# A change to a kernel

A Trainium2 kernel in Tile for eight cores. Each change is traced through the code before it is run; then its result is given, and at the end why.

## The inputs

From the reference program:

~~~python
D_MODEL = 2048
BATCH = 1
SEQ = 256
DEPTH = 1
N_META = 16
GLA_HEADS = 4
GLA_KDIM = D_MODEL // 2
GLA_VDIM = D_MODEL
GLA_DK = GLA_KDIM // GLA_HEADS
GLA_DV = GLA_VDIM // GLA_HEADS
GLA_GATE_RANK = 16
GLA_GATE_TAU = 16.0
GLA_CHUNK = 64
MLA_HEADS = D_MODEL // 128
MLA_Q_LORA = D_MODEL // 4
MLA_KV_LORA = D_MODEL // 4
MLA_NOPE = 128
MLA_ROPE = 64
MLA_QK = MLA_NOPE + MLA_ROPE
MLA_V = 128
ROPE_THETA = 10000.0
Q_BLOCK = 128
FF_HIDDEN = -(-(8 * D_MODEL) // (3 * 256)) * 256
EPS = 1e-6
IN_SPLITS = (GLA_KDIM, GLA_KDIM, GLA_VDIM, GLA_VDIM, GLA_GATE_RANK,
             MLA_Q_LORA, MLA_KV_LORA, MLA_ROPE, D_MODEL, D_MODEL)
N_IN = sum(IN_SPLITS)
kernel_name = "hybrid_gla_mla_gated_block"
_drawn_inputs = setup_float32
def setup_float32(seed: int = 0) -> dict:
    key = jax.random.key(0)
    ks = jax.random.split(key, 20)
    f32 = jnp.float32
    def nrm(k, shape, fan_in):
        return jax.random.normal(k, shape, f32) * (fan_in ** -0.5)
    def gain(k, shape):
        return 1.0 + 0.02 * jax.random.normal(k, shape, f32)
    return {
        "x": jax.random.normal(ks[0], (BATCH, SEQ, D_MODEL), f32),
        "meta_tokens": jax.random.normal(ks[1], (N_META, D_MODEL), f32),
        "norm1_g": gain(ks[2], (DEPTH, D_MODEL)),
        "w_in": nrm(ks[3], (DEPTH, D_MODEL, N_IN), D_MODEL),
        "gla_gate_w2": nrm(ks[4], (DEPTH, GLA_GATE_RANK, GLA_KDIM), GLA_GATE_RANK),
        "gla_gate_b": 0.1 * jax.random.normal(ks[5], (DEPTH, GLA_KDIM), f32),
        "gla_onorm_g": gain(ks[6], (DEPTH, GLA_DV)),
        "w_branch_a": nrm(ks[7], (DEPTH, GLA_VDIM, D_MODEL), GLA_VDIM),
        "q_a_norm_g": gain(ks[8], (DEPTH, MLA_Q_LORA)),
        "w_uq": nrm(ks[9], (DEPTH, MLA_Q_LORA, MLA_HEADS * MLA_QK), MLA_Q_LORA),
        "kv_a_norm_g": gain(ks[10], (DEPTH, MLA_KV_LORA)),
        "w_ukv": nrm(ks[11], (DEPTH, MLA_KV_LORA, MLA_HEADS * (MLA_NOPE + MLA_V)), MLA_KV_LORA),
        "q_norm_g": gain(ks[12], (DEPTH, MLA_QK)),
        "k_norm_g": gain(ks[13], (DEPTH, MLA_QK)),
        "w_branch_b": nrm(ks[14], (DEPTH, MLA_HEADS * MLA_V, D_MODEL), MLA_HEADS * MLA_V),
        "w_out": nrm(ks[15], (DEPTH, D_MODEL, D_MODEL), D_MODEL),
        "norm2_g": gain(ks[16], (DEPTH, D_MODEL)),
        "w_gate_up": nrm(ks[17], (DEPTH, D_MODEL, 2 * FF_HIDDEN), D_MODEL),
        "w_down": nrm(ks[18], (DEPTH, FF_HIDDEN, D_MODEL), FF_HIDDEN),
    }
def setup_float32(seed=0):
    import zlib
    import numpy as np
    out = dict(_drawn_inputs(seed))
    spreads = {}
    factors = {'norm1_g': 3.769,
     'gla_gate_b': 3.622,
     'gla_onorm_g': 7.954,
     'q_a_norm_g': 8.0,
     'kv_a_norm_g': 8.0,
     'q_norm_g': 8.0,
     'k_norm_g': 8.0,
     'norm2_g': 13.071}
    for name, (base, spread) in spreads.items():
        noise = np.random.default_rng([zlib.crc32(name.encode()), seed]).standard_normal(out[name].shape)
        drawn = base * np.exp(spread * noise) if base else spread * noise
        out[name] = __import__('jax').numpy.asarray(drawn.astype(out[name].dtype))
    for name, factor in factors.items():
        out[name] = (out[name] * factor).astype(out[name].dtype)
    return out
def setup_inputs():
    return {k: jnp.asarray(v).astype(jnp.bfloat16) for k, v in setup_float32(0).items()}
~~~

## The kernel

This version passes the check below.

~~~python
import numpy as np
import ml_dtypes
from concourse import mybir, bass
F32, BF, FH = mybir.dt.float32, mybir.dt.bfloat16, mybir.dt.float16
AF = mybir.ActivationFunctionType
OP = mybir.AluOpType
EPS = 1e-6
ACT_SET = "natural_log_exp_and_others"
ALL = ("core_a", "core_b", "hbm")
L, NM = 272, 16
DEPTH = 4
SILU_SET = "silu_and_others"
def input_shard_spec():
    return {
        "gla_gate_w2": (None, None, ("core_a", "core_b")),
        "gla_gate_b": (None, ("core_a", "core_b")),
        "gla_onorm_g": (None, "hbm"),
        "w_branch_a": (None, None, ALL),
        "w_uq": (None, None, ALL),
        "w_ukv": (None, None, ALL),
        "w_branch_b": (None, None, ALL),
        "w_out": (None, None, ALL),
        "norm2_g": (None, ALL),
        "w_down": (None, None, ALL),
    }
def _consts():
    bf = ml_dtypes.bfloat16
    i = np.arange(128)
    cb = np.zeros((128, 128 * 3 + 514 + 272), np.float32)
    cb[:, 0:128] = np.eye(128)
    cb[:, 128:256] = 1.0
    cb[:, 256:384] = np.where(i[None, :] <= i[:, None], 0.0, -1e30)
    s = np.arange(272)
    t = np.arange(256) + NM
    chunk = lambda p: np.where(p < NM, -1, (p - NM) // 64)
    m = ((s[:, None] <= t[None, :]) & (chunk(s)[:, None] <= chunk(t)[None, :])).astype(np.float32)
    cb[:, 384:640] = m[0:128]
    cb[:, 640:832] = m[128:256, 64:]
    cb[0:16, 832:896] = m[256:272, 192:]
    cb[0:64, 896] = 1.0
    cb[64:128, 897] = 1.0
    ch = np.zeros((128, 400), np.float32)
    ch[:, 384:400] = i[:, None] // 8 == np.arange(16)[None, :]
    ch[:, 0:128] = np.eye(128)
    for j in range(128):
        ch[j % 64, 128 + j] = 1.0
        ch[(j % 64 + 32) % 64, 256 + j] = 1.0
    cf = np.zeros((128, 2 * 272), np.float32)
    inv = 1.0 / (10000.0 ** (np.arange(0, 64, 2, dtype=np.float32) / 64))
    ang = np.arange(L, dtype=np.float32)[None, :] * inv[:, None].astype(np.float32)
    for j in range(128):
        q = j % 64
        cf[j, 0:272] = np.cos(ang[q % 32])
        cf[j, 272:544] = np.sin(ang[q % 32]) * (-1.0 if q < 32 else 1.0)
    cb[:, 898:1170] = 1.0
    cb[:, [898 + p for p in (0, 16, 80, 144, 208)]] = 0.0
    c8 = np.zeros((8, 8, 388), np.float32)
    for c in range(8):
        c8[c, c, 0] = 1.0
        c8[c, 0:4, 1] = 1.0
        c8[c, 4:8, 2] = 1.0
        c8[c, 4:8, 4:132] = 1.0
        c8[c, (c // 2) * 2:(c // 2) * 2 + 2, 132:260] = 1.0
        c8[c, :, 260:388] = 1.0
    cs = np.zeros((8, 128, 2), np.float32)
    cs[0::2] = 1 / 16
    cs[1::2] = (-1 / 16, 1.0)
    return cb.astype(bf), ch.astype(np.float16), cf, c8, cs
def kernel(tc, ins, outs):
    nc = tc.nc
    V, A, P, S, G = nc.vector, nc.scalar, nc.tensor, nc.sync, nc.gpsimd
    out = outs[0]
    cbn, chn, cfn, c8n, csn = _consts()
    cb_d, ch_d = nc.inline_tensor(cbn, name="cb_d"), nc.inline_tensor(chn, name="ch_d")
    cf_d, c8_d = nc.inline_tensor(cfn, name="cf_d"), nc.inline_tensor(c8n.reshape(64, 388), name="c8_d")
    cs_d = nc.inline_tensor(csn.reshape(1024, 2), name="cs_d")
    pid = S.partition_id()
    head = pid // 2
    with (
        tc.sbuf_pool(name="sb", bufs=1) as sb,
        tc.sbuf_pool(name="ar", bufs=1) as ar,
        tc.psum_pool(name="ps", bufs=1) as pp,
        nc.allow_non_contiguous_dma(reason="small column slices"),
        nc.allow_low_precision(reason="bf16 activations"),
        tc.manual_schedule(engines={mybir.EngineType.PE, mybir.EngineType.DVE, mybir.EngineType.Activation,
                                   mybir.EngineType.SP}),
    ):
        def T(name, shape, dt, **kw):
            return sb.tile(shape, dt, name=name, **kw)
        KB = 1024
        base = {"x": 0, "x2": 0, "x3": 0, "w": 24 * KB, "w2": 24 * KB, "v": 44 * KB, "v2": 44 * KB,
                "j": 68 * KB, "h": 72 * KB, "g": 81 * KB, "t": 89 * KB, "t2": 89 * KB}
        pos = dict(base)
        size = {F32: 4, BF: 2, FH: 2}
        def E(reg, name, shape, dt, bufs=1):
            n = int(np.prod(shape[1:])) * size[dt]
            n = (n + 31) // 32 * 32
            t = ar.tile(shape, dt, name=name, offset=pos[reg], bufs=bufs)
            pos[reg] += n * bufs
            return t
        def PS(dt=F32, cols=512):
            return pp.tile([128, cols], dt, name="acc", tag="acc", bufs=8)
        def PT(dt):
            return pp.tile([128, 1024], dt, name="tp", tag="acc", bufs=8)
        def mm(o, l, r, start=True, stop=True):
            P.matmul(o, lhsT=l, rhs=r, start=start, stop=stop, skip_group_check=True)
        A.preload_act_table_set(ACT_SET)
        def rsq(o, i, eps, scale=1.0):
            A.activation(o, i, AF.Ln, bias=eps, scale=scale)
            A.activation(o, o, AF.Exp, scale=-0.5)
        wrm = T("wrm", [128, 512], BF)
        V.memset(wrm[:], 0.0)
        chain = []
        def ld(o, i, depth=DEPTH, after=None):
            d = S.dma_start(out=o, in_=i)
            for dep in ([chain[-depth]] if len(chain) >= depth else []) + ([after] if after else []):
                tc.add_manual_dep(d.ins, dep.name, mybir.DependencyInfo(
                    mybir.DependencyClass.Sync, mybir.DependencyReason.DATA), reason="few loads in flight")
            chain.append(d.ins)
        def ldk(w, v, nk, step=4, depth=DEPTH, after=None):
            for k in range(0, nk, step):
                ld(w[:, k:k + step, :], v[:, k:k + step, :], depth, after)
        xt = [E("x", f"x{t}", [128, 2048], BF) for t in range(2)]
        xm = E("x", "xm", [16, 2048], BF)
        xm8 = T("xm8", [128, 256], BF)
        ch = T("ch", [128, 400], FH)
        cb = T("cb", [128, 1170], BF)
        cf = T("cf", [128, 544], F32)
        c8 = T("c8", [8, 388], F32)
        cs = T("cs", [128, 2], F32)
        grow = T("grow", [32, 128], BF)
        lrow = T("lrow", [8, 128], BF)
        rrow = T("rrow", [2, 64], BF)
        A.dma_start(out=ch[:], in_=ch_d[:, :])
        S.dma_start(out=xm8[:], in_=ins["meta_tokens"][:, :].rearrange("t (c n) -> (t c) n", c=8))
        S.dma_start(out=xm[:], in_=ins["meta_tokens"][:, :])
        for t in range(2):
            for c in range(2):
                S.dma_start(out=xt[t][:, c * 1024:(c + 1) * 1024],
                            in_=ins["x"][0, t * 128:(t + 1) * 128, c * 1024:(c + 1) * 1024])
        A.dma_start(out=grow[0:16, :], in_=ins["norm1_g"][0, :].rearrange("(k p) -> k p", p=128))
        w_in, w_gu = ins["w_in"], ins["w_gate_up"]
        def load_in(reg, name, cols, off, depth=DEPTH):
            w = E(reg, name, [128, 16, cols], BF)
            ldk(w, w_in[0, :, bass.ds(off, cols)].rearrange("(k p) n -> p k n", p=128), 16, 8 if cols < 256 else 4, depth)
            return w
        wl = load_in("w", "wl", 128, pid * 128 + 6160, 4)
        S.dma_start(out=c8[:], in_=c8_d[bass.ds(pid * 8, 8), :])
        S.dma_start(out=cs[:], in_=cs_d[bass.ds(pid * 128, 128), :])
        G.dma_start(out=lrow[0:4, :], in_=ins["q_a_norm_g"][0, :].rearrange("(k p) -> k p", p=128))
        G.dma_start(out=lrow[4:8, :], in_=ins["kv_a_norm_g"][0, :].rearrange("(k p) -> k p", p=128))
        wx = E("x", "wx", [128, 16, 80], BF)
        ld(wx[:, :, 0:64], w_in[0, :, 7184:7248].rearrange("(k p) n -> p k n", p=128), 4)
        ld(wx[:, :, 64:80], w_in[0, :, 6144:6160].rearrange("(k p) n -> p k n", p=128), 4)
        ld(cb[:], cb_d[:, :], 4)
        G.dma_start(out=grow[16:18, :], in_=ins["norm2_g"][0, :].rearrange("(k p) -> k p", p=128))
        G.dma_start(out=grow[18:20, :], in_=ins["gla_gate_b"][0, :].rearrange("(k p) -> k p", p=128))
        G.dma_start(out=grow[20:22, :], in_=ins["gla_onorm_g"][0, :].rearrange("(k p) -> k p", p=128))
        G.dma_start(out=grow[22:23, :], in_=ins["q_norm_g"][0:1, 0:128])
        G.dma_start(out=grow[23:24, :], in_=ins["k_norm_g"][0:1, 0:128])
        G.dma_start(out=rrow[0:1, :], in_=ins["q_norm_g"][0:1, 128:192])
        G.dma_start(out=rrow[1:2, :], in_=ins["k_norm_g"][0:1, 128:192])
        w2 = T("w2", [128, 256], BF)
        G.dma_start(out=w2[64:80, :], in_=ins["gla_gate_w2"][0, :, :])
        wqk = load_in("w", "wqk", 256, (pid % 2) * 1024 + head * 256)
        wuq = T("wuq", [128, 4, 384], BF)
        wukv = T("wukv", [128, 4, 512], BF)
        ldk(wuq, ins["w_uq"][0, :, :].rearrange("(k p) n -> p k n", p=128), 4, 2, 3)
        ld(cf[:], cf_d[:, :], 3)
        ldk(wukv, ins["w_ukv"][0, :, :].rearrange("(k p) n -> p k n", p=128), 4, 2, 3)
        wv = load_in("w", "wv", 256, pid * 256 + 2048)
        wr = load_in("v", "wr", 256, pid * 256 + 4096)
        wza = load_in("v", "wza", 256, pid * 256 + 7248)
        wzb = load_in("v", "wzb", 256, pid * 256 + 9296)
        def load_col(name, key, after=None):
            w = T(name, [128, 16, 256], BF)
            ldk(w, ins[key][0, :, :].rearrange("(k p) n -> p k n", p=128), 16, 4, 3, after)
            return w
        identb, onesb, negm = cb[:, 0:128], cb[:, 128:256], cb[:, 256:384]
        identh, pdup, pswp = ch[:, 0:128], ch[0:64, 128:256], ch[0:64, 256:384]
        cosT, sinT, rst = cf[:, 0:272], cf[:, 272:544], cb[:, 898:1170]
        onehot, sel2, selkv = c8[:, 0:1], c8[:, 1:3], c8[:, 4:132]
        selpair, sel8 = c8[:, 132:260], c8[:, 260:388]
        zg = T("zg", [128, 8, L], FH)
        lsq = T("lsq", [8, L], F32)
        qkg = E("x", "qkg", [128, 8, 2 * L], BF)
        gsq = T("gsq", [8, 256], F32)
        hsq = [T(f"hsq{t}", [8, 128], F32) for t in range(2)]
        sem = {}
        cur = []
        def open_c(recvs):
            cx = tc.collective(replica_groups=[list(range(8))], shared_outs=[r[:] for r in recvs], sems=len(recvs))
            cc = cx.__enter__()
            sem.update({id(r): q for r, q in zip(recvs, cc.sems)})
            cur[:] = [(cx, cc)]
        def close_c():
            cur[0][0].__exit__(None, None, None)
        def gather(dst, src, pat="R p f -> S p R f", key="repeat"):
            s = sem[id(dst)]
            cc = cur[0][1]
            inc = cc.remote_dma_broadcast_einops(dst[:], src, remote_sem=s, **{key: pat})
            cc.wait_inc(s, inc, acquire=[dst[:]])
        def warm(n):
            w = PS()
            for _ in range(n):
                mm(w[:], wrm[:, 0:128], wrm[:])
        open_c([zg, lsq, qkg])
        warm(8)
        gcol = T("gcol", [128, 32], F32)
        stat = T("stat", [128, 8], F32)
        junk = E("j", "junk", [128, 1024], BF)
        dg = E("j", "dg", [128, 272], F32)
        onesf = E("j", "onesf", [128, 128], F32)
        V.memset(onesf[:], 1.0)
        hT = E("h", "hT", [128, 16, L], BF)
        toks = [(xt[0], 128, 16), (xt[1], 128, 144)]
        gb4 = lambda k, m, n: gcol[:, k:k + m].unsqueeze(2).to_broadcast([128, m, n])
        def turn(t, g):
            tp = PS()
            for k in range(4):
                kk = g * 4 + k
                mm(tp[:, k * 128:(k + 1) * 128], toks[t][0][:, kk * 128:(kk + 1) * 128], identh)
            return tp
        def put(t, g, tp):
            V.tensor_tensor(hT[:, g * 4:g * 4 + 4, toks[t][2]:toks[t][2] + 128], tp[:].rearrange("p (k n) -> p k n", k=4),
                            gb4(g * 4, 4, 128), op=OP.mult)
        def squares(t, h):
            A.activation(junk[:], xt[t][:, h * 1024:(h + 1) * 1024], AF.Square,
                         accum_out=stat[:, 2 * t + h:2 * t + h + 1])
        gpid = G.partition_id()
        ghead = gpid // 2
        A.activation(junk[:, 0:256], xm8[:], AF.Square, accum_out=stat[:, 4:5])
        gp = PS()
        mm(gp[:, 0:16], grow[0:16, :], identh[0:16, 0:16])
        V.tensor_copy(gcol[:, 0:16], gp[:, 0:16])
        A.activation(dg[:, 0:16], ch[:, 384:400], AF.Copy, scale=stat[:, 4:5])
        tm = PS()
        for k in range(16):
            mm(tm[:, k * 16:(k + 1) * 16], xm[:, k * 128:(k + 1) * 128], identh[0:16, 0:16])
        V.tensor_tensor(hT[:, :, 0:16], tm[:, 0:256].rearrange("p (k n) -> p k n", k=16), gb4(0, 16, 16), op=OP.mult)
        for t in range(2):
            for h in range(2):
                ga, gb_ = turn(t, 2 * h), turn(t, 2 * h + 1)
                put(t, 2 * h, ga)
                put(t, 2 * h + 1, gb_)
                squares(t, h)
                warm(2)
        for t in range(2):
            A.activation(stat[:, 5 + t:6 + t], stat[:, 2 * t:2 * t + 1], AF.Identity,
                         bias=stat[:, 2 * t + 1:2 * t + 2])
            A.activation(dg[:, 16 + 128 * t:144 + 128 * t], identh, AF.Copy, scale=stat[:, 5 + t:6 + t])
        lrowf = T("lrowf", [8, 128], F32)
        V.tensor_copy(lrowf[:], lrow[:])
        def proj(w, c0, m, n0=0, mid={}):
            ps = PS()
            for k in range(16):
                if k in mid:
                    mid[k]()
                mm(ps[:m, 0:L - n0], w[:, k, c0:c0 + m], hT[:, k, n0:L], k == 0, k == 15)
            return ps
        Bc = T("Bc", [128, L], F32)
        B2 = T("B2", [1, L], F32)
        def scale_row():
            bp = PS()
            mm(bp[:, 0:L], onesf[:], dg[:])
            rsq(Bc[:], bp[:, 0:L], EPS, 1 / 2048)
            V.tensor_tensor(B2[:], Bc[0:1, :], Bc[0:1, :], op=OP.mult)
        lgc = T("lgc", [128, 1], F32)
        def lat_gain():
            lg = PS()
            mm(lg[:, 0:1], lrowf[:], onehot)
            V.tensor_copy(lgc[:], lg[:, 0:1])
        def lat_mid():
            scale_row()
            lat_gain()
        ps = proj(wl, 0, 128, mid={11: lat_mid})
        zl = E("t", "zl", [128, L], FH)
        zsq = E("t", "zsq", [128, L], BF)
        V.scalar_tensor_tensor(zl[:], ps[:, 0:L], lgc[:], Bc[:], op0=OP.mult, op1=OP.mult)
        A.activation(zsq[:], ps[:, 0:L], AF.Square)
        gather(zg, zl[:])
        rgh = T("rgh", [64, 2], FH)
        gq, gbv, g2c = gcol[:, 22:23], gcol[:, 18:20], gcol[:, 16:18]
        s192, s512 = 192 ** 0.5, 512 ** 0.5
        gsc = T("gsc", [128, 4], F32)
        def gains():
            gt = PS()
            mm(gt[:, 0:24], grow[0:24, :], identh[0:24, 0:24])
            V.tensor_copy(gcol[:, 16:24], gt[:, 16:24])
            gr = PS()
            mm(gr[0:64, 0:2], rrow[:, :], identh[0:2, 0:2])
            V.tensor_copy(rgh[:], gr[0:64, 0:2])
            V.tensor_scalar(gsc[:, 0:1], gcol[:, 23:24], s192, None, op0=OP.mult)
            V.tensor_scalar(gsc[:, 1:3], gcol[:, 20:22], s512, None, op0=OP.mult)
        zs = T("zs", [1, L], F32)
        def lat_squares():
            sp = PS()
            mm(sp[0:1, 0:L], onesb[:, 0:1], zsq[:])
            V.tensor_tensor(zs[:], sp[0:1, 0:L], B2[:], op=OP.mult)
            gather(lsq, zs[:], "R p f -> S (R p) f")
        xp = proj(wx, 0, 80, mid={8: lat_squares, 12: gains})
        kl = E("t", "kl", [80, L], FH)
        V.tensor_tensor(kl[:], xp[0:80, 0:L], Bc[0:80, :], op=OP.mult)
        krq = E("t", "krq", [64, L], BF)
        A.activation(krq[:], kl[0:64, :], AF.Square)
        rgc = T("rgc", [128, 4], F32)
        def rope_gains():
            rg = PS()
            mm(rg[:, 0:2], pdup, rgh[:])
            mm(rg[:, 2:4], pswp, rgh[:])
            V.tensor_copy(rgc[:, 0:4:2], rg[:, 0:4:2])
            V.tensor_scalar(rgc[:, 1:4:2], rg[:, 1:4:2], s192, None, op0=OP.mult)
        wrs = T("wrs", [128, 4, 2, 2, 64], BF)
        uqv = wuq[:].rearrange("p k (h d) -> p k h d", h=2)
        pos["u"] = pos["t"]
        b = E("t", "b", [128, 2, L], F32)
        mn = E("t", "mn", [128, 2, L], F32)
        ln = E("t", "ln", [128, 2, L], F32)
        def gate_logits():
            for a in range(2):
                lgt = PS()
                mm(lgt[:, 0:L], w2[64:80, a * 128:(a + 1) * 128], kl[64:80, :])
                A.activation(ln[:, a, :], lgt[:, 0:L], AF.Abs, bias=gbv[:, a:a + 1])
                V.tensor_scalar(mn[:, a, :], lgt[:, 0:L], gbv[:, a:a + 1], 0.0, op0=OP.add, op1=OP.min)
                A.activation(ln[:, a, :], ln[:, a, :], AF.Exp, scale=-1.0)
                A.activation(ln[:, a, :], ln[:, a, :], AF.Ln, bias=1.0)
        qp = [proj(wqk, 0, 128, mid={8: rope_gains, 3: gate_logits})]
        kd_p, ks_p = PS(), PS()
        mm(kd_p[:, 0:L], pdup, kl[0:64, :])
        mm(ks_p[:, 0:L], pswp, kl[0:64, :])
        eb = E("t", "eb", [128, 2, L], F32)
        ec = T("ec", [128, 2, 4], F32)
        qk = E("t", "qk", [128, 2, L], BF)
        krot, krt = E("t", "krot", [128, L], F32), E("t", "krt", [128, L], F32)
        for a in range(2):
            V.tensor_tensor(mn[:, a, :], mn[:, a, :], ln[:, a, :], op=OP.subtract)
            V.tensor_tensor_scan(b[:, a, :], rst, mn[:, a, :], 0.0, op0=OP.mult, op1=OP.add)
            A.activation(eb[:, a, :], b[:, a, :], AF.Exp, scale=cs[:, 0:1])
            G.tensor_tensor(eb[:, a, :], eb[:, a, :], Bc[:], op=OP.mult)
        for h in range(2):
            V.tensor_copy(wrs[:, :, 0, h], uqv[:, :, h, 128:192])
            V.tensor_copy(wrs[:, :, 1, h, 0:32], uqv[:, :, h, 160:192])
            V.tensor_copy(wrs[:, :, 1, h, 32:64], uqv[:, :, h, 128:160])
        rcx = E("t", "rcx", [128, L], F32)
        tt = []
        def lat_norm():
            rcp = PS()
            mm(rcp[:, 0:L], selkv, lsq[:])
            t_ = PS()
            for j in range(2):
                mm(t_[:, 2 * j:2 * j + 2], lsq[:, 16 + 128 * j:144 + 128 * j], sel2)
            tt.append(t_)
            rsq(rcx[:], rcp[:, 0:L], EPS, 1 / 512)
        qp.append(proj(wqk, 128, 128, mid={8: lat_norm}))
        tt = tt[0]
        for a in range(2):
            V.scalar_tensor_tensor(qk[:, a, :], qp[a][:, 0:L], cs[:, 1:2], eb[:, a, :], op0=OP.mult, op1=OP.mult)
        zgn = E("t", "zgn", [128, 4, L], FH)
        for k in (0, 2):
            V.tensor_tensor(zgn[:, k:k + 2, :], zg[:, 4 + k:6 + k, :],
                            rcx[:].unsqueeze(1).to_broadcast([128, 2, L]), op=OP.mult)
        gather(qkg, qk[:].rearrange("p a f -> p (a f)"))
        A.activation(ec[:], b[:, :, 15:208:64], AF.Exp, scale=1 / 16)
        blk = [(0, 128), (128, 128), (256, 16)]
        eq = T("eq", [128, 2], F32)
        for t in range(2):
            V.tensor_scalar(eq[:, t:t + 1], tt[:, 2 * t:2 * t + 1], 192 * EPS / 512, 192 * EPS * EPS,
                            op0=OP.mult, op1=OP.add)
        skn = E("t", "skn", [128, 2, L], BF)
        khn = E("t", "khn", [128, 2, L], FH)
        khr = E("t", "khr", [128, L], FH)
        fr = E("t", "fr", [128, 2, L], F32)
        qn = E("t", "qn", [128, 2, 256], FH)
        sqn = E("t", "sqn", [128, 2, 256], BF)
        sqr = E("t", "sqr", [128, 256], BF)
        qrt = E("t", "qrt", [128, 2, 256], F32)
        qro = E("t", "qro", [128, 256], FH)
        vm = E("t", "vm", [128, 3, 256], BF)
        vT = E("t", "vT", [128, 2, L], BF)
        vt = E("t", "vt", [128, 3, 256], BF)
        kps = []
        def kup(h):
            kp = PS()
            kps.append(kp)
            for k in range(4):
                mm(kp[:, 0:L], wukv[:, k, h * 256:h * 256 + 128], zgn[:, k, :], k == 0, k == 3)
            A.activation(skn[:, h, :], kp[:, 0:L], AF.Square)
        def kfac(h):
            s2 = PS()
            mm(s2[:, 0:L], onesb[0:64, :], krq[:], True, False)
            mm(s2[:, 0:L], onesb, skn[:, h, :], False, True)
            rsq(fr[:, h, :], s2[:, 0:L], 192 * EPS)
        def kfin(h):
            V.scalar_tensor_tensor(khn[:, h, :], kps[h][:, 0:L], gsc[:, 0:1], fr[:, h, :], op0=OP.mult, op1=OP.mult)
            hs = slice(64 * h, 64 * h + 64)
            V.tensor_tensor(khr[hs, :], krot[hs, :], fr[hs, h, :], op=OP.mult)
        def qup(h):
            ps = PS()
            for k in range(4):
                mm(ps[:, 0:256], wuq[:, k, h * 192:h * 192 + 128], zg[:, k, 16:], k == 0, k == 3)
            A.activation(sqn[:, h, :], ps[:, 0:256], AF.Square)
            A.activation(qn[:, h, :], ps[:, 0:256], AF.Copy, scale=gq)
        def qrope(u):
            ps = PS()
            for k in range(4):
                mm(ps[:, 0:256], wrs[:, k, u].rearrange("p h d -> p (h d)"), zg[:, k, 16:], k == 0, k == 3)
            if u == 0:
                A.activation(sqr[:], ps[:, 0:256], AF.Square)
            V.scalar_tensor_tensor(qrt[:, u, :], ps[:, 0:256], rgc[:, 2 * u:2 * u + 1], (cosT, sinT)[u][:, 16:],
                                   op0=OP.mult, op1=OP.mult)
        qup(0)
        qup(1)
        qrope(0)
        qrope(1)
        V.scalar_tensor_tensor(krot[:], kd_p[:, 0:L], rgc[:, 1:2], cosT, op0=OP.mult, op1=OP.mult)
        V.scalar_tensor_tensor(krt[:], ks_p[:, 0:L], rgc[:, 3:4], sinT, op0=OP.mult, op1=OP.mult)
        G.tensor_tensor(krot[:], krot[:], krt[:], op=OP.add)
        V.tensor_tensor(qro[:], qrt[:, 0, :], qrt[:, 1, :], op=OP.add)
        kup(0)
        kup(1)
        kfac(0)
        kfac(1)
        kfin(0)
        qs_p = PS()
        for t in range(2):
            for h in range(2):
                o = qs_p[:, 2 * t + h:2 * t + h + 1]
                mm(o, sqn[:, h, t * 128:(t + 1) * 128], onesb[:, 0:1], True, False)
                mm(o, sqr[:, t * 128:(t + 1) * 128], cb[:, 896 + h:897 + h], False, True)
        kfin(1)
        rq = T("rq", [128, 4], F32)
        for t in range(2):
            rsq(rq[:, 2 * t:2 * t + 2], qs_p[:, 2 * t:2 * t + 2], eq[:, t:t + 1])
        kvv = wukv[:].rearrange("p k (h d) -> p k h d", h=2)
        for j, (s0, n) in enumerate(blk):
            ps = PS()
            for k in range(4):
                mm(ps[:n, 0:256].rearrange("p (h d) -> p h d", h=2), zgn[:, k, s0:s0 + n], kvv[:, k, :, 128:256],
                   k == 0, k == 3)
            A.activation(vm[:n, j, :], ps[:n, 0:256], AF.Copy)
        close_c()
        oag = E("x2", "oag", [128, 8, 512], BF)
        obg = E("x2", "obg", [128, 8, 512], BF)
        mg = [E("x2", f"mg{t}", [128, 8, 256], BF) for t in range(2)]
        hgg = [E("g", f"hgg{t}", [128, 8, 256], BF) for t in range(2)]
        open_c([gsq, oag, obg, *mg, *hgg, *hsq])
        loc = E("u", "loc", [128, 2, 2, L], BF)
        G.dma_start(out=loc[:].rearrange("p q a f -> p q (a f)"), in_=qkg[:, bass.ds(ghead * 2, 2), :])
        wba = load_col("wba", "w_branch_a")
        wbb = load_col("wbb", "w_branch_b")
        kks = [E("u", f"kk{i}", [128, 2, L], BF) for i in range(4)]
        st8 = T("st8", [128, 4, 4], F32)
        pns, pes = [], []
        def scores(t, h):
            nk = 144 + 128 * t
            u = 2 * t + h
            hs = slice(64 * h, 64 * h + 64)
            ts_ = slice(t * 128, (t + 1) * 128)
            sc = PS()
            mm(sc[:, 0:nk], qn[:, h, ts_], khn[:, h, 0:nk], True, False)
            mm(sc[:, 0:nk], qro[hs, ts_], khr[hs, 0:nk], False, False)
            mm(sc[:, nk - 128:nk], identb, negm, False, True)
            V.reduce_max(st8[:, u, 0:1], sc[:, 0:nk], axis=mybir.AxisListType.X)
            V.tensor_scalar(st8[:, u, 1:2], st8[:, u, 0:1], rq[:, u:u + 1], -1.0, op0=OP.mult, op1=OP.mult)
            pe = sb.tile([128, L], F32, name="pe", bufs=2)
            A.activation(pe[:, 0:nk], sc[:, 0:nk], AF.Exp, bias=st8[:, u, 1:2], scale=rq[:, u:u + 1],
                         accum_out=st8[:, u, 2:3])
            pes.append(pe)
        def weights(t, h):
            nk = 144 + 128 * t
            u = 2 * t + h
            pn = E("t", f"pn{u}", [128, L], BF)
            V.reciprocal(st8[:, u, 3:4], st8[:, u, 2:3])
            V.tensor_scalar(pn[:, 0:nk], pes[u][:, 0:nk], st8[:, u, 3:4], None, op0=OP.mult)
            pns.append(pn)
        def attend(t, h):
            nk = 144 + 128 * t
            u = 2 * t + h
            kb = [b_ for b_ in ((0, 128), (128, 16 if t == 0 else 128), (256, 16)) if b_[0] < nk]
            tp = PT(BF)
            pT = sb.tile([128, 3, 128], BF, name="pT", bufs=4)
            for j, (s0, n) in enumerate(kb):
                P.transpose(tp[:n, j * 128:(j + 1) * 128], pns[u][:, s0:s0 + n], identb)
            A.activation(pT[:, 0:1 + t, :], tp[:, 0:128 * (1 + t)].rearrange("p (j f) -> p j f", f=128), AF.Copy)
            A.activation(pT[0:16, 1 + t, :], tp[0:16, 128 * (1 + t):128 * (2 + t)], AF.Copy)
            return pT, kb
        def pv(t, h, pT, kb):
            for j, (s0, n) in enumerate(kb):
                mm(ob_p[:, h * 256 + t * 128:h * 256 + (t + 1) * 128], vm[:n, j, h * 128:(h + 1) * 128],
                   pT[:n, j, :], j == 0, j == len(kb) - 1)
        def vproj(a):
            ps = proj(wv, a * 128, 128)
            V.tensor_tensor(vT[:, a, :], ps[:, 0:L], Bc[:], op=OP.mult)
        scores(0, 0)
        scores(0, 1)
        weights(0, 0)
        scores(1, 0)
        weights(0, 1)
        scores(1, 1)
        weights(1, 0)
        weights(1, 1)
        vproj(0)
        prev = loc[:, 1]
        for i in range(4):
            st, en = 16 + 64 * i, (128, 256, 256, 272)[i]
            for a in range(2):
                V.tensor_scalar(kks[i][:, a, 0:st], prev[:, a, 0:st], ec[:, a, i:i + 1], None, op0=OP.mult)
            V.tensor_copy(kks[i][:, :, st:en], loc[:, 1, :, st:en])
            prev = kks[i]
        vproj(1)
        a0 = attend(0, 0)
        a1 = attend(0, 1)
        sr = T("sr", [128, 2, 256], BF)
        rth = E("t", "rth", [128, 2, 256], F32)
        rr = E("t", "rr", [128, 2, 256], F32)
        og = E("t", "og", [128, 2, 256], F32)
        rps = {}
        def rproj(a):
            rps[a] = proj(wr, a * 128, 128, 16)
        def rgate(a):
            ps = rps[a]
            V.tensor_tensor(rr[:, a, :], ps[:, 0:256], Bc[:, 16:], op=OP.mult)
            A.activation(rth[:, a, :], rr[:, a, :], AF.Exp, scale=-1.0)
            V.tensor_scalar(rth[:, a, :], rth[:, a, :], 1e19, None, op0=OP.min)
            A.activation(rth[:, a, :], rth[:, a, :], AF.Ln, bias=1.0)
            A.activation(rth[:, a, :], rth[:, a, :], AF.Exp, scale=-1.0)
            V.tensor_tensor(sr[:, a, :], rr[:, a, :], rth[:, a, :], op=OP.mult)
        sg = T("sg", [128, 2, 2, 256], F32)
        def zproj(u, a):
            ps = proj((wza, wzb)[u], a * 128, 128, 16)
            V.tensor_tensor(sg[:, u, a, :], ps[:, 0:256], Bc[:, 16:], op=OP.mult)
            A.activation(sg[:, u, a, :], sg[:, u, a, :], AF.Exp, scale=-1.0)
            V.tensor_scalar(sg[:, u, a, :], sg[:, u, a, :], 1e19, None, op0=OP.min)
            A.activation(sg[:, u, a, :], sg[:, u, a, :], AF.Ln, bias=1.0)
            A.activation(sg[:, u, a, :], sg[:, u, a, :], AF.Exp, scale=-1.0)
        for j, (s0, n) in enumerate(blk):
            tp = PT(BF)
            for a in range(2):
                P.transpose(tp[:n, a * 128:(a + 1) * 128], vT[:, a, s0:s0 + n], identb)
            A.activation(vt[:n, j, :], tp[:n, 0:256], AF.Copy)
        am = [E("u", "am0", [128, 256], BF), E("u", "am1", [128, 192], BF), E("u", "am2", [16, 64], BF)]
        mks = [cb[:, 384:640], cb[:, 640:832], cb[0:16, 832:896]]
        for j, (s0, n) in enumerate(blk):
            ps = PS()
            for i in range(j and j if j < 2 else 3, 4):
                c0 = (i - (0, 1, 3)[j]) * 64
                for a in range(2):
                    mm(ps[:n, c0:c0 + 64], kks[i][:, a, s0:s0 + n],
                       loc[:, 0, a, 16 + i * 64:16 + (i + 1) * 64], a == 0, a == 1)
            w = (256, 192, 64)[j]
            V.tensor_tensor(am[j][:], ps[:n, 0:w], mks[j], op=OP.mult)
        rproj(0)
        op_ = PS()
        for a in range(2):
            for j, (s0, n) in enumerate(blk):
                t0 = (0, 64, 192)[j]
                mm(op_[:, a * 256 + t0:(a + 1) * 256], vt[:n, j, a * 128:(a + 1) * 128], am[j][:], j == 0, j == 2)
        osq = E("t", "osq", [128, 512], BF)
        A.activation(osq[:], op_[:], AF.Square)
        rgate(0)
        ob_p = PS()
        pv(0, 0, *a0)
        pv(0, 1, *a1)
        sp = PS()
        for a in range(2):
            mm(sp[0:1, 0:256], onesb[:, 0:1], osq[:, a * 256:(a + 1) * 256], a == 0, a == 1)
        gs = T("gs", [1, 256], F32)
        gsi = V.tensor_copy(gs[:], sp[0:1, 0:256])
        gather(gsq, gs[:], "R p f -> S (R p) f")
        a0 = attend(1, 0)
        a1 = attend(1, 1)
        rproj(1)
        rgate(1)
        pv(1, 0, *a0)
        pv(1, 1, *a1)
        ob = E("t", "ob", [128, 512], BF)
        V.tensor_copy(ob[:], ob_p[:])
        gather(obg, ob[:])
        for a in range(2):
            V.scalar_tensor_tensor(og[:, a, :], op_[:, a * 256:(a + 1) * 256], gsc[:, 1 + a:2 + a], sr[:, a, :],
                                   op0=OP.mult, op1=OP.mult)
        zproj(0, 0)
        rp = PS()
        mm(rp[:, 0:256], selpair, gsq[:])
        rb = E("t", "rb", [128, 256], F32)
        rsq(rb[:], rp[:, 0:256], 512 * EPS)
        oa = E("t", "oa", [128, 2, 256], BF)
        for a in range(2):
            oai = V.tensor_tensor(oa[:, a, :], og[:, a, :], rb[:], op=OP.mult)
        gather(oag, oa[:].rearrange("p a f -> p (a f)"))
        xs = T("xs", [128, 2, 256], BF)
        ld(xs[:], ins["x"][0, :, bass.ds(pid * 256, 256)].rearrange("(t p) n -> p t n", p=128))
        wo = load_col("wo", "w_out", oai.ins)
        gv = w_gu[0, :, :].rearrange("(k p) n -> p k n", p=128)
        wg1 = E("w2", "wg1", [128, 16, 512], BF)
        ldk(wg1[:, :, 0:256], gv[:, :, bass.ds(pid * 704, 256)], 16)
        ldk(wg1[:, :, 256:512], gv[:, :, bass.ds(pid * 704 + 5632, 256)], 16)
        zproj(0, 1)
        zproj(1, 0)
        zproj(1, 1)
        wg2 = E("v2", "wg2", [128, 16, 896], BF)
        ldk(wg2[:, :, 0:448], gv[:, :, bass.ds(pid * 704 + 256, 448)], 16, 4)
        gu3 = gv[:, :, bass.ds(pid * 704 + 5632 + 256, 384)]
        v3 = lambda ap: ap.rearrange("p (a f) -> p a f", a=2)
        m1 = E("t2", "m1", [128, 2, 256], F32)
        m2 = [E("t2", f"m2{t}", [128, 2, 128], F32) for t in range(2)]
        mt = [E("t2", f"mt{t}", [128, 256], BF) for t in range(2)]
        hg = [E("t2", f"hg{t}", [128, 256], BF) for t in range(2)]
        hq = [E("t2", f"hq{t}", [128, 256], BF) for t in range(2)]
        hb = T("hb", [128, 2, 2, 128], BF)
        for t in range(2):
            ts_ = slice(t * 128, (t + 1) * 128)
            ya = PS()
            for a in range(2):
                for k in range(16):
                    c0 = (k % 2) * 256 + t * 128
                    mm(ya[:, a * 128:(a + 1) * 128], wba[:, k, a * 128:(a + 1) * 128], oag[:, k // 2, c0:c0 + 128],
                       k == 0, k == 15)
            V.tensor_tensor(m1[:, :, ts_], v3(ya[:, 0:256]), sg[:, 0, :, ts_], op=OP.mult)
            yb = PS()
            for a in range(2):
                for k in range(16):
                    c0 = (k % 2) * 256 + t * 128
                    mm(yb[:, a * 128:(a + 1) * 128], wbb[:, k, a * 128:(a + 1) * 128], obg[:, k // 2, c0:c0 + 128],
                       k == 0, k == 15)
            V.tensor_tensor(m2[t][:], v3(yb[:, 0:256]), sg[:, 1, :, ts_], op=OP.mult)
            mti = V.tensor_tensor(v3(mt[t][:]), m1[:, :, ts_], m2[t][:], op=OP.add)
            gather(mg[t], mt[t][:])
            if t == 1:
                ld(wg2[:, :, 448:512], gv[:, :, bass.ds(pid * 704 + 5632 + 640, 64)], after=mti.ins)
        for t in range(2):
            ps = PS()
            for a in range(2):
                o = ps[:, a * 128:(a + 1) * 128]
                mm(o, xs[:, t, a * 128:(a + 1) * 128], identb, True, False)
                for k in range(16):
                    mm(o, wo[:, k, a * 128:(a + 1) * 128], mg[t][:, k // 2, (k % 2) * 128:(k % 2 + 1) * 128],
                       False, k == 15)
            hgi = V.tensor_tensor(v3(hg[t][:]), v3(ps[:, 0:256]), g2c.unsqueeze(2).to_broadcast([128, 2, 128]), op=OP.mult)
            gather(hgg[t], hg[t][:])
            for c in ((0, 4),) if t == 0 else ((4, 8), (8, 12), (12, 16)):
                ld(wg2[:, c[0]:c[1], 512:896], gu3[:, c[0]:c[1], :], after=hgi.ins)
            A.activation(hq[t][:], ps[:, 0:256], AF.Square)
            A.activation(hb[:, :, t, :], v3(ps[:, 0:256]), AF.Copy)
        def hsum(t):
            sp = PS()
            for a in range(2):
                mm(sp[0:1, 0:128], onesb[:, 0:1], hq[t][:, a * 128:(a + 1) * 128], a == 0, a == 1)
            hs1 = sb.tile([1, 128], F32, name="hs1", bufs=2)
            V.tensor_copy(hs1[:], sp[0:1, 0:128])
            gather(hsq[t], hs1[:], "R p f -> S (R p) f")
        hsum(0)
        hsum(1)
        wd = E("t2", "wd", [128, 5, 8, 256], BF)
        wdm = E("t2", "wdm", [64, 8, 256], BF)
        wdv = ins["w_down"][0, :, :].rearrange("(r q) n -> r q n", r=8)
        for i in (0, 1):
            ld(wd[:, i], wdv[:, i * 128:(i + 1) * 128, :].rearrange("r p n -> p r n"))
        ld(wdm[:], wdv[:, 640:704, :].rearrange("r p n -> p r n"))
        for i in (2, 3, 4):
            ld(wd[:, i], wdv[:, i * 128:(i + 1) * 128, :].rearrange("r p n -> p r n"))
        close_c()
        ag01 = [E("x3", f"ag01{t}", [128, 8, 256], BF) for t in range(2)]
        agm = E("x3", "agm", [64, 8, 256], BF)
        ag = {i: E("x3", f"ag{i}", [128, 8, 256], BF) for i in (2, 3, 4)}
        fo = [E("t2", f"fo{t}", [128, 8, 256], BF) for t in range(2)]
        rh = E("t2", "rh", [128, 256], F32)
        gs_l = [E("t2", f"gs_{q}", [128, 256], F32) for q in range(2)]
        us_l = [E("t2", f"us_{q}", [128, 256], F32) for q in range(2)]
        si_l = [E("t2", f"si_{q}", [128, 256], F32) for q in range(2)]
        act01 = [E("t2", f"act01{q}", [128, 256], BF) for q in range(2)]
        actm = E("t2", "actm", [64, 256], BF)
        act = {i: E("t2", f"act{i}", [128, 256], BF) for i in (2, 3, 4)}
        fin = [E("t2", f"fin{q}", [128, 256], BF) for q in range(2)]
        open_c([*ag01, agm, *ag.values(), *fo])
        def norm2(t):
            rp = PS()
            mm(rp[:, 0:128], sel8, hsq[t][:])
            o = rh[:, t * 128:(t + 1) * 128]
            rsq(o, rp[:, 0:128], EPS, 1 / 2048)
        def glu(q, gps, ups, r, dst, n):
            p = dst.shape[0]
            g_, u_, s_ = gs_l[q][:p, 0:n], us_l[q][:p, 0:n], si_l[q][:p, 0:n]
            V.tensor_tensor(g_, gps, r[:p], op=OP.mult)
            A.activation(s_, g_, AF.Silu)
            V.tensor_tensor(u_, ups, r[:p], op=OP.mult)
            V.tensor_tensor(dst, u_, s_, op=OP.mult)
        def up(w, c0, o, t):
            for k in range(16):
                mm(o, w[:, k, c0:c0 + 128], hgg[t][:, k // 2, (k % 2) * 128:(k % 2 + 1) * 128], k == 0, k == 15)
        cnt = 0
        g1 = []
        for t in range(2):
            for i in range(2):
                ps = PS()
                up(wg1, i * 128, ps[:, 0:128], t)
                up(wg1, 256 + i * 128, ps[:, 128:256], t)
                g1.append(ps)
            if t == 0:
                norm2(0)
                norm2(1)
                A.preload_act_table_set(SILU_SET)
            for i in range(2):
                ps = g1[2 * t + i]
                glu(cnt % 2, ps[:, 0:128], ps[:, 128:256], rh[:, t * 128:(t + 1) * 128],
                    act01[t][:, i * 128:(i + 1) * 128], 128)
                cnt += 1
            gather(ag01[t], act01[t][:])
        ps = PS()
        for t in range(2):
            up(wg2, 384, ps[:, t * 128:(t + 1) * 128], t)
        glu(cnt % 2, ps[0:64, 0:256], ps[64:128, 0:256], rh[:], actm[:], 256)
        cnt += 1
        gather(agm, actm[:])
        for i in (2, 3, 4):
            ps = PS()
            for t in range(2):
                up(wg2, (i - 2) * 128, ps[:, t * 128:(t + 1) * 128], t)
            for t in range(2):
                up(wg2, 512 + (i - 2) * 128, ps[:, 256 + t * 128:256 + (t + 1) * 128], t)
            glu(cnt % 2, ps[:, 0:256], ps[:, 256:512], rh[:], act[i][:], 256)
            cnt += 1
            gather(ag[i], act[i][:])
        da = [PS(), PS()]
        for t in range(2):
            for a in range(2):
                mm(da[t][:, a * 128:(a + 1) * 128], hb[:, a, t, :], identb, a == 0, False)
        def down(t, i, last=False):
            for r in range(8):
                if i == "m":
                    l, w = agm[:, r, t * 128:(t + 1) * 128], wdm[:, r, :]
                elif i < 2:
                    l, w = ag01[t][:, r, i * 128:(i + 1) * 128], wd[:, i, r, :]
                else:
                    l, w = ag[i][:, r, t * 128:(t + 1) * 128], wd[:, i, r, :]
                mm(da[t][:, 0:256], l, w, False, last and r == 7)
        for i in (0, 1):
            for t in range(2):
                down(t, i)
        for i in ("m", 2):
            for t in range(2):
                down(t, i)
        for t in range(2):
            down(t, 3)
            down(t, 4, True)
            V.tensor_copy(fin[t][:], da[t][:, 0:256])
            gather(fo[t], fin[t][:])
            S.dma_start(out=out[0, t * 128:(t + 1) * 128, :], in_=fo[t][:].rearrange("p r n -> p (r n)"))
        close_c()
~~~

## The check

Each version is built for the chip and then run in the instruction-level simulator with its race detector on. The run must end, and the outputs must be finite and agree with the reference within bounds. A version can fail by a data race, a semaphore race, a deadlock, NaN or inf, wrong values, a read of memory that it has not written, or a refusal by the build. The simulator fills memory that was never written with NaN and refuses most reads of bytes that still belong to an earlier tile. Tile gives a tile its slot at its first write; tiles of one tag take their slots in the order in which the code first writes them, while other ready work may be reordered; a deadlock over slots is found when the kernel is built. The race detector takes semaphore waits and drains, with what follows from them, as order. Queue order serves between TensorE's matmuls and transposes, except in the row-tile case below; on another engine it does not order a compute instruction's write after an earlier compute instruction's read, whatever the distance. It also counts as data races, when nothing orders them, two engines on one PSUM bank and 32-partition quadrant, reads included; two matmuls from different row tiles of one tiling mode into one bank and quadrant; and two Pool instructions in which different Q7 cores both read or both write the same 16 partitions, the cores being counted from each operand's start partition. A wait on an engine's compute instruction covers its earlier compute instructions. Most reads of SBUF or PSUM bytes last written under another tensor's name are refused, padding included.

## Change 1, to the kernel above

~~~diff
--- before.py
+++ after.py
@@ -83,7 +83,7 @@
         nc.allow_non_contiguous_dma(reason="small column slices"),
         nc.allow_low_precision(reason="bf16 activations"),
         tc.manual_schedule(engines={mybir.EngineType.PE, mybir.EngineType.DVE, mybir.EngineType.Activation,
-                                   mybir.EngineType.SP}),
+                                   mybir.EngineType.SP, mybir.EngineType.Pool}),
     ):
         def T(name, shape, dt, **kw):
             return sb.tile(shape, dt, name=name, **kw)
~~~

### Trace

1. There is one hunk. The set given to `tc.manual_schedule(engines=...)` gains `mybir.EngineType.Pool`. No buffer, bank, semaphore, tag, shape or index changes. Only the freedom of the Pool stream changes: PE, DVE, Activation and SP were already in the set, and now Pool is too, so its instructions are kept in written order.

2. The Pool stream as written is: the loads of `lrow`, `grow`, `rrow` and `w2`; `G.partition_id()`; `G.tensor_tensor(eb...)` twice; `G.tensor_tensor(krot...)`; and the `loc` copy from `qkg`. Whatever a collective puts on Pool stands among these. The engine for `remote_dma_broadcast_einops`, `wait_inc` and the entry is chosen inside helpers that are not printed.

3. Can a plain Pool instruction now wait for a later Pool one? The early loads write fresh `T` tiles. The `eb` product reads `eb[:, a, :]` from the preceding ACT Exp and `Bc` from `scale_row`, called at k=11 of the `wl` projection. The `krot` add reads `krot` and `krt`, written just above it. Every producer is written earlier, so written order satisfies them all.

4. Can the gathers lock cores against each other? All eight cores trace the same order: `zg`, `lsq`, `qkg`, then `gsq`, `obg`, `oag`, `mg[0]`, `mg[1]`, and so on. If each wait follows its send on Pool, every core has sent before it waits. `zl` needs no Pool result. `lsq` needs `zs` from DVE. `qkg` needs `qk`, which needs `eb` from Pool, written earlier. This closes on the program order of the sends.

5. Do the receive tiles overlay something that a later Pool instruction still reads? In region `x`, `x0` and `x1` take 4096 bytes each (0 to 8192), `xm` 4096 (to 12288), `wx` 16*80*2 = 2560 (to 14848), and `qkg` 8*544*2 = 8704 (14848 to 23552). In `x2`, which also starts at 0, `oag` is 0 to 8192, `obg` 8192 to 16384, `mg0` 16384 to 20480 and `mg1` 20480 to 24576. So `obg`, `mg0` and `mg1` all lie on bytes of `qkg`.

6. Who reads `qkg` last? `G.dma_start(out=loc[:]..., in_=qkg[:, bass.ds(ghead * 2, 2), :])`, on Pool. It is written after `open_c([gsq, oag, obg, *mg, *hgg, *hsq])`. Entering that collective offers the receive tiles to peers as `shared_outs`, and a core must signal that they are ready before remote writes arrive. That signal cannot truthfully come before `qkg` is released, and the release depends on all accessors of `qkg`, the `loc` copy included.

7. With Pool free to reorder, the `loc` copy can be lifted above a blocked ready signal. With Pool in written order, a ready signal on Pool stands ahead of the copy: the signal waits for the release of `qkg`, the release waits for the copy, and the copy waits behind the signal. That is a cycle inside one core, on every schedule, and the scheduler would find it at build. Two conditions remain unseen: that the signals are Pool instructions, and that they are traced at entry rather than at the first send.

8. Does the write side of the copy add anything? `loc` starts at `pos["u"]`, which is 4*544 = 2176 bytes into `t`. It takes 2176 bytes and covers exactly `b`. The last reader of `b` is the `ec` Exp, written earlier on ACT. That closes.

9. Do the other collectives have the same shape? The first puts `qkg` at 14848, after `wx`, on fresh bytes. The third puts `ag01`, `agm` and `ag` over `oag`, `obg` and `mg`, whose last readers are matmuls written before `close_c()`. `fo` starts at 7168 + 20480 + 4096 = 31744 bytes into `t2`, over old `t` tiles whose readers are also earlier. Only the second opening has a reader written after it.

10. Could the change expose a race? It only narrows Pool's order. Semaphores are still generated from the same accesses, and operands stay in SBUF, as the Trainium skill requires for GpSimd, which cannot access PSUM. Values, space and operand rules do not change.

11. Weighing: the one fault found is the cycle through the second `open_c` and the `loc` copy. If the ready signals sit on Pool at entry, it is certain and is met at build. If they sit elsewhere or are traced lazily, nothing else fails. The forecast is a deadlock, held with moderate confidence because the helper's engine is not printed.

Verdict before the run: it deadlocks (chance of passing: 33 in 100).

### Result

The version deadlocked.

~~~text
concourse.bass_interp.DeadlockException: Deadlock detected!
Tile obg_573 (needed by I-578, InstRemoteDMABroadcastHostgenTriggerAnt from kernel.py::193) is waiting for a slot of tag 'offset=8192 bytes=8192 bufs=1 align_bytes=32' of pool 'ar' (bufs=1); live tiles on the bytes of that tag's free slots: qkg_184.
Tile mg0_574 (needed by I-578, InstRemoteDMABroadcastHostgenTriggerAnt from kernel.py::193) is waiting for a slot of tag 'offset=16384 bytes=4096 bufs=1 align_bytes=32' of pool 'ar' (bufs=1); live tiles on the bytes of that tag's free slots: qkg_184.
Tile mg1_575 (needed by I-578, InstRemoteDMABroadcastHostgenTriggerAnt from kernel.py::193) is waiting for a slot of tag 'offset=20480 bytes=4096 bufs=1 align_bytes=32' of pool 'ar' (bufs=1); live tiles on the bytes of that tag's free slots: qkg_184.
If tiles on the same bytes must be live at the same time, give one of them other bytes, for example with offset= or a larger ring window.
Core 0, ins I-579, InstRegisterAlu from kernel.py::193 deadlocked waiting for instruction I-578, InstRemoteDMABroadcastHostgenTriggerAnt from kernel.py::193 to start in instruction I-579
Core 0, ins I-581, InstDMACopy from kernel.py::448 deadlocked waiting for instruction I-579, InstRegisterAlu from kernel.py::193 to start in instruction I-581
Core 0, ins I-659, InstTensorScalarPtr from kernel.py::507 deadlocked waiting for instruction I-581, InstDMACopy from kernel.py::448 to complete in instruction I-659
Core 0, ins I-660, InstTensorScalarPtr from kernel.py::507 deadlocked waiting for instruction I-581, InstDMACopy from kernel.py::448 to complete in instruction I-660
Core 0, ins I-660, InstTensorScalarPtr from kernel.py::507 deadlocked waiting for instruction I-659, InstTensorScalarPtr from kernel.py::507 to start in instruction I-660
Core 0, ins I-661, InstTensorCopy from kernel.py::508 deadlocked waiting for instruction I-581, InstDMACopy from kernel.py::448 to complete in instruction I-661
[cut]
~~~

## Trying a fix

Step 7 found this cycle. Core 0's I-578, from `kernel.py::193`, needs `obg`, `mg0` and `mg1` on bytes held by `qkg_184`; the copy I-581 (line 448) waits behind it through I-579. Ordered Pool needs the `loc` copy written before the second `open_c`.

~~~diff
--- before.py
+++ after.py
@@ -444,7 +444,7 @@
         mg = [E("x2", f"mg{t}", [128, 8, 256], BF) for t in range(2)]
         hgg = [E("g", f"hgg{t}", [128, 8, 256], BF) for t in range(2)]
-        open_c([gsq, oag, obg, *mg, *hgg, *hsq])
         loc = E("u", "loc", [128, 2, 2, L], BF)
         G.dma_start(out=loc[:].rearrange("p q a f -> p q (a f)"), in_=qkg[:, bass.ds(ghead * 2, 2), :])
+        open_c([gsq, oag, obg, *mg, *hgg, *hsq])
         wba = load_col("wba", "w_branch_a")
         wbb = load_col("wbb", "w_branch_b")
~~~

The copy now precedes the entry on Pool, so `qkg` can be released before the receive tiles are needed. The copy waits only for the `qkg` count, whose sends every core has already written, and for `b`, last read by the earlier `ec` Exp. Offsets and totals stay equal. The remaining risk is a later Pool order fault hidden by this one; the third opening has no reader of overlaid bytes after it, so a pass is likely. Chance of passing: 88 in 100.

The patched version passed the check.

The pass confirms that the cycle is gone and that the third opening runs with Pool in written order; the patched version was not run on a chip. The patch cures the fault and keeps `mybir.EngineType.Pool` in the set. The order it writes is one that the trigger needed anyway, since the trigger cannot start before `qkg` is released. The forecast's "waits only for" leaves out `ghead`, computed earlier on Pool. No other opening needs mending.

## Why change 1 failed

A tile placed over live bytes waits for their last use, as the message shows, and under a kept order that last use must not stand behind the waiter on its own engine. Before the change, Pool was not in the `manual_schedule` set, so the `loc` copy could be scheduled ahead of the blocked trigger although it was written after it.

On a chip. The build stops while the instructions are being ordered, so no program exists and nothing reaches a chip.

The trace in hindsight. The forecast was right, and steps 5 to 7 decided it.

One clause of step 4 is false: `zl` does need a Pool result. It is scaled by `lgc`, which `lat_gain` makes from `lrowf`, a copy of `lrow`, and `lrow` is loaded by `G.dma_start`, as step 2 lists. Those loads are written before the first `open_c`, so the step's conclusion stands.

Steps 6 and 7 left open where the readiness work sits and when it is traced. The result settles it: the trigger belongs to the opening, needs all three receive tiles at once, and holds the Pool copy behind it. Step 4's "If each wait follows its send on Pool" was also a guess. `wait_inc` by default only declares a gain and holds no engine, so the step's closing did not need that condition. The third opening, cleared in step 9, completed in the patched version.

To carry over. When the engine that carries the opening's trigger, here Pool, is added to a kept-order schedule, check each collective opening whose receive tiles lie on older bytes: no remaining use of those bytes may be, or depend on, an instruction that this engine keeps behind the opening.
